# A change to a kernel

A Trainium2 kernel in raw Bass. Each change is traced through the code before it is run; then its result is given, and at the end why.

## The inputs

From the reference program:

~~~python
D_MODEL = 1024
BATCH = 1
SEQ = 256
DEPTH = 2
DEC_BATCH = 8
DEC_SEQ = 4
PAST_LEN = 1024
PAGE_SIZE = 128
N_EVEN = (DEPTH + 1) // 2
N_ODD = DEPTH // 2
H_A = 8
D_A = 64
Q_BLOCK = 128
MIX_A = H_A * D_A
H_B = 4
DK_B = 128
DV_B = 128
CONV_W = 4
DELTA_CHUNK = 64
CONV_DIM = H_B * (2 * DK_B + DV_B)
MIX_B = H_B * DV_B
MIX_EVEN = MIX_A + MIX_B
EVEN_WIDTHS = (MIX_A, MIX_A, MIX_A, H_A, CONV_DIM, H_B, H_B, MIX_B)
EVEN_PROJ = MIX_A * 3 + H_A + CONV_DIM + 2 * H_B + MIX_B
D_C = 2 * D_MODEL
H_C = 8
GD_C = D_C // H_C
CHUNK_C = 128
N_GROUPS = 4
EXPERTS_PER_GROUP = 8
N_EXPERTS = N_GROUPS * EXPERTS_PER_GROUP
TOP_K_INNER = 2
D_EXPERT = 256
EPS = 1e-6
kernel_name = 'fox_deltanet_gmlp_hmoe_step'
~~~

The reference program's inputs, by name, type and shape:

~~~text
x_prompt: float32 [1, 256, 1024]
x_sample: float32 [8, 4, 1024]
cache_k: float32 [1, 80, 128, 8, 64]
cache_v: float32 [1, 80, 128, 8, 64]
cache_logf: float32 [1, 80, 128, 8]
state_delta: float32 [1, 8, 4, 128, 128]
state_conv: float32 [1, 8, 3, 1536]
page_table: int32 [8, 8]
norm_mix: float32 [2, 1024]
norm_ffn: float32 [2, 1024]
norm_final: float32 [1024]
w_in_even: float32 [1, 1024, 3600]
w_out_even: float32 [1, 1024, 1024]
fox_forget_bias: float32 [1, 8]
dn_conv_w: float32 [1, 4, 1536]
dn_a_log: float32 [1, 4]
dn_dt_bias: float32 [1, 4]
dn_norm_w: float32 [1, 128]
w_in_odd: float32 [1, 1024, 4096]
gm_ln_w: float32 [1, 2048]
gm_ln_b: float32 [1, 2048]
gm_spatial_w: float32 [1, 8, 128, 128]
gm_spatial_b: float32 [1, 8, 128]
w_out_odd: float32 [1, 2048, 1024]
moe_router_group: float32 [2, 1024, 4]
moe_router_expert: float32 [2, 1024, 32]
moe_w_gate: float32 [2, 32, 1024, 256]
moe_w_up: float32 [2, 32, 1024, 256]
moe_w_down: float32 [2, 32, 256, 1024]
~~~

## The kernel

This version passes the check below. Parts that the changes do not touch are left out, as marked.

~~~python
from contextlib import ExitStack
import concourse.bass as bass
from concourse import mybir
F32 = mybir.dt.float32
I32 = mybir.dt.int32
ALU = mybir.AluOpType
ACT = mybir.ActivationFunctionType
AX = mybir.AxisListType
P = 128
D = 1024
KD = D // P
TP, NB, QS = 256, 8, 4
TS = NB * QS
T = TP + TS
# ... lines 15 to 19 left out
HB, DB = 4, 128
# ... lines 21 to 26 left out
NE = NG * EG
# ... lines 28 to 40 left out
MSLOTS, RSLOTS = 3 * QE, 20
# ... lines 42 to 49 left out
SEMS = """x_loaded small_loaded rest_loaded pagetab_loaded ss_done rms_done h_ready hT_ps hT_dve hT_act
# ... lines 51 to 57 left out
 dl_o_ps dl_o dl_osq dl_oss_ps dl_mixed dl_vexp dl_su_ps dl_su dl_st_out
  x_new ws_loaded ws_ps ws_done   gm_v_ps gm_v gm_u_ps gm_u gm_sum gm_sq
 gm_m_ps gm_m up_home rr_rows gm_o_ps rl_ps rl_sb rt_e4x rank_ps flag_ready meta_rdy
 p_rdy p_chain pw_rdy spb_ps spb_ev g_ps xgd xga gu_ps silu act t_ps at_ev dn_ps y_ev o_ps xadd
 hot_ps hot_act side_dve wd_half wd_last part_loaded part_ps
 rr_done  out_misc s0_stored dve_chain act_chain pool_chain """.split()
class Named(dict):
    __getattr__ = dict.__getitem__
def build(nc, t):
    ctx = ExitStack()
    with ctx:
# ... lines 69 to 71 left out
        s_w = [ctx.enter_context(nc.semaphore(f"w_slot{i}")) for i in range(RSLOTS)]
        s_k = [ctx.enter_context(nc.semaphore(f"k_slot{i}")) for i in range(4)]
        s_v = [ctx.enter_context(nc.semaphore(f"v_quad{i}")) for i in range(2)]
        ps = ctx.enter_context(nc.psum_tensor("ps", [P, 8, 512], F32))
# ... lines 76 to 78 left out
        arena = sb("arena", [P, RSLOTS * UNIT + 1441])
        ring = arena[:, 0:RSLOTS * UNIT].rearrange("p (s n) -> p s n", s=RSLOTS)
# ... lines 81 to 146 left out
        A = 10692
# ... lines 148 to 168 left out
        mixT = hT
        S0 = wk(0, NB * HB, P)
# ... lines 171 to 178 left out
        vexp = wk(A, NB, P)
# ... lines 180 to 190 left out
        k4, dq4 = wk(5632, P), wk(5760, TS)
# ... lines 192 to 208 left out
        M = (RSLOTS - SLOTS) * UNIT
# ... lines 210 to 222 left out
        homes = [(cst[:, 512:1536], 4), (work[:, M + 384:M + 1408], 4), (lfp[:, :, :, :].rearrange("p a b c -> p (a b c)"), 2),
# ... lines 224 to 228 left out
        for tile_, n_pieces in homes:
            for piece in range(n_pieces):
                HOMES.append((len(HOMES) // KD, len(HOMES) % KD, tile_[:, DE * piece:DE * (piece + 1)], tile_, piece, n_pieces))
# ... lines 232 to 283 left out
        def cview(u):
            return ring[:, u % SLOTS, :].rearrange("p (c d) -> p c d", c=2)
# ... lines 286 to 291 left out
        in_slot = [[w for p, w in enumerate(SEQ) if p % RSLOTS == sl and p not in (QE, QE + 1)] for sl in range(RSLOTS)]
        def place(what):
            sl = SEQ.index(what) % RSLOTS
# ... lines 295 to 315 left out
        def wait_moe(eng, layer, r, u):
            if isinstance(r, int) and u in AT_HOME:
                eng.wait_ge(s.up_home, 16 * len(homes) * (layer + 1))
            elif isinstance(r, int):
                wait_first(eng, layer, ("unit", u))
                if RSLOTS <= u < RSLOTS + QE:
# ... lines 322 to 391 left out
        def _(sp):
            for i, (r0, n) in enumerate(TOK):
# ... lines 394 to 409 left out
            def even_used(u):
# ... lines 411 to 414 left out
                else:
                    sp.wait_ge(s.gm_o_ps, 5)
            def odd_used(j):
                if j < 8:
                    sp.wait_ge(s.gm_v_ps, v_no("s0" if j < 4 else "s1"))
                elif j < 16:
                    sp.wait_ge(s.gm_u_ps, 2 * (j - 8) + 2)
                elif j < 23:
                    sp.wait_ge(s.w_used, 3 + j - 15)
                else:
                    sp.wait_ge(s.gm_o_ps, 10)
            def place_of(u, r=0):
                q, j = u // MSLOTS, u % MSLOTS
                if j >= 2 * QE:
                    return QE * q + j - 2 * QE
                return QE * q + [w for w in range(QE) if u in (gate_no(r, q, w), up_no(r, q, w))][0]
            def moe_load(layer, r, u, which=None):
                j = u % MSLOTS
                e = place_of(u, r)
                gates = [gate_no(r, u // MSLOTS, w) for w in range(QE)]
                m = WD if j >= 2 * QE else WG if u in gates else WU
                w = m[layer, e:e + 1] if which is None else m[layer, bass.ds(which, 1)]
                load(moe_slot(r, u), w.rearrange("e (p k) f -> p (e k f)", p=P))
            def down_cols(layer, u, which, part):
                sl, cs = moe_slot(0, u), DOWN_COLS[part]
                sp.dma_start(ring[:, sl, :].rearrange("p (c d) -> p c d", c=FT)[:, :, cs],
                             WD[layer, bass.ds(which, 1)].rearrange("e (p c) d -> p (e c) d", p=P)[:, :, cs])\
                    .then_inc((s_w[sl], s.wd_half, s.wd_last)[part], 16)
            def up_half(layer, u, which, hf):
                sl, cs = moe_slot(0, u), slice(UNIT // 2 * hf, UNIT // 2 * (hf + 1))
                sp.dma_start(ring[:, sl, cs], WU[layer, bass.ds(which, 1)].rearrange("e (p k) f -> p (e k f)", p=P)[:, cs])\
                    .then_inc(s.part_loaded if hf else s_w[sl], 16)
            def first_free(layer, u):
                old = u - RSLOTS
                q, j = old // MSLOTS, old % MSLOTS
                if old in [gate_no(0, 0, w) for w in range(QE)]:
                    sp.wait_ge(s.part_ps, 6 * layer + 4)
                elif j < 2 * QE:
                    sp.wait_ge(s.gu_ps, past(layer, 0, NQ, q + 1))
                else:
                    sp.wait_ge(s.dn_ps, past(layer, 0, NQ, q + 1))
                if place_of(old) == X_EXPERT:
                    sp.wait_ge(s.hot_ps, 4 * layer + (2 if j < 2 * QE else 3))
            def round_free(layer, r, u):
                q, j = u // MSLOTS, u % MSLOTS
                if j == 0:
# ... lines 461 to 470 stand in the diff
                        c0 = KD * e + k0 - at
                        sp.dma_start(tile_[:, DE * c0:DE * (c0 + k1 - k0)],
                                     WU[layer, e:e + 1].rearrange("e (p k) f -> p (e k f)", p=P)[:, DE * k0:DE * k1])\
                            .then_inc(s.up_home, 16)
            def fill_even():
                def over_weights(*us):
                    for u in us:
                        even_used(EVEN_UNITS - SLOTS + (u - EVEN_UNITS) % SLOTS)
                        moe_load(0, 0, in_slot[u][0][1])
                over_weights(2, 3, 4, 5)
                sp.wait_ge(s.dl_oss_ps, 1)
# ... lines 482 to 500 stand in the diff
                        odd_used(ODD_UNITS - SLOTS + u)
                        moe_load(1, 0, in_slot[u][0][1])
                sp.wait_ge(s.gm_sum, 6)
                for u in (14, 15):
                    moe_load(1, 0, u)
                over_weights(0)
                sp.wait_ge(s.gm_m, mix_no(NU - 1) + 1)
                for u in (11, 12, 13, 16):
                    moe_load(1, 0, u)
                sp.wait_ge(s.out_misc, 16 * 13)
                for u in (8, 9, 10):
                    moe_load(1, 0, u)
                over_weights(1, 2, 3)
                moe_load(1, 0, 17)
                over_weights(4, 5, 6, 7)
# ... lines 516 to 522 stand in the diff
                m = WD if j >= 2 * QE else WG if u in gates else WU
                sl, cs = moe_slot(0, u), slice(UNIT // 4 * qr, UNIT // 4 * (qr + 1))
                sp.dma_start(ring[:, sl, cs], m[layer, e:e + 1].rearrange("e (p k) f -> p (e k f)", p=P)[:, cs])\
                    .then_inc(s_w[sl] if qr == 3 else s.part_loaded, 16)
            def first_loads(layer):
                for qr in range(3):
                    sp.wait_ge(s.part_ps, 6 * layer + 1 + qr)
                    for u in range(RSLOTS, RSLOTS + QE):
                        refill_quarter(layer, u, qr)
                for u in range(RSLOTS, RSLOTS + QE):
                    first_free(layer, u)
                    refill_quarter(layer, u, 3)
                for u in range(RSLOTS + QE + len(AT_HOME), MOE_UNITS):
                    if u == MSLOTS * X_TURN + len(AT_HOME):
                        sp.wait_ge(s.flag_ready, layer + 1)
                    which = None
                    if u >= MSLOTS * X_TURN:
                        which = sp.value_load(perm[0:1, place_of(u):place_of(u) + 1], min_val=0, max_val=NE - 1)
                    first_free(layer, u)
                    if u < MOE_UNITS - 2 * QE:
                        moe_load(layer, 0, u, which)
                    elif u < MOE_UNITS - QE:
                        up_half(layer, u, which, 0)
                    else:
                        if u == MOE_UNITS - QE:
                            for v in range(MOE_UNITS - 2 * QE, MOE_UNITS - QE):
                                up_half(layer, v, sp.value_load(perm[0:1, place_of(v):place_of(v) + 1], min_val=0,
                                                                max_val=NE - 1), 1)
                        down_cols(layer, u, which, 0)
                for part in (1, 2):
                    for u in range(MOE_UNITS - QE, MOE_UNITS):
                        down_cols(layer, u, sp.value_load(perm[0:1, place_of(u):place_of(u) + 1], min_val=0, max_val=NE - 1),
                                  part)
            def odd_load(j):
                load(oslot(j), odd_src[j])
            def odd_first(r):
                sp.wait_ge(s.gu_ps, past(0, r, NQ, NQ))
                for j in range(SLOTS):
                    odd_load(j)
            def final_weights(r):
                sp.wait_ge(s.gu_ps, past(1, r, NQ, NQ))
                sp.dma_start(nfw, t["norm_final"].rearrange("(o d) -> o d", o=1).partition_broadcast(P))\
                    .then_inc(s.ws_loaded, 16)
# ... lines 566 to 608 left out
            sp.dma_start(S0[:, :, :], t["state_delta"][0].rearrange("b h k v -> k (b h) v")).then_inc(s.s0_loaded, 16)
            for layer in range(2):
# ... lines 611 to 615 left out
                with sp.If(more(sp, layer) > 0):
                    with sp.Fori(1, ROUNDS) as r:
                        for u in range(MOE_UNITS):
                            round_free(layer, r, u)
                            moe_load(layer, r, u)
# ... lines 621 to 646 left out
            for j, i in enumerate(ROWS_FIRST):
# ... lines 648 to 650 left out
                sp.dma_start(dst, htok[0:m, i, :]).then_inc(s.out_misc, 16)
            sp.wait_ge(s.out_misc, 16 * 16)
# ... lines 653 to 744 left out
            pool.wait_ge(s.vpage_free, 32)
            pool.wait_ge(s_k[2], 64 * 4)
            v_load(1, 1)
            pool.wait_ge(s.dl_t_ps, inv_no(6, 1))
            nc.gpsimd.memset(wqf, 0.0).then_inc(s.pool_chain, 1)
        @block.tensor
        def _(pe):
            mm = nc.tensor.matmul
            tr = nc.tensor.transpose
            def hT_copied(n, k):
                pe.wait_ge((s.hT_dve, s.hT_act)[k % 2], 4 * n + k // 2 + 1)
            def transpose_k(n, k, tiles=ROWS_FIRST):
                if k >= 4:
                    hT_copied(n, k - 4)
                for i in tiles:
                    last = tr(ps[:, x_bank(k), P * i:P * (i + 1)], x[:, i, k::KD], ident[:, :])
                if 1 in tiles:
                    last.then_inc(s.hT_ps, 1)
            def transpose_tile(src, j, late=()):
                for k in range(KD):
                    for jj in range(j + 1) if j == 2 and k in late else (j,):
                        if j < 2 and k in late:
                            continue
                        i = ROWS_FIRST[jj]
                        last = tr(ps[:, k, P * i:P * (i + 1)], src[:, i, k::KD], ident[:, :])
                    if j == 2:
                        last.then_inc(s.hT_ps, 1)
            def spin(bank, n):
                for _ in range(n):
                    mm(ps[:, bank, 0:2 * P], ident[:, :], cum[:, 0:2 * P], start=True, stop=True)
            def out_proj(j, c):
                if c == 0:
                    wait_even(pe, 14 + j)
                w = cview(14 + j)
                for i in range(2):
                    for hf in range(2):
                        mm(ps[:, 2 * i + hf, :], mixT[:, 2 * j + c, P * i:P * (i + 1)],
                           w[:, c, 512 * hf:512 * (hf + 1)],
                           start=(j == 0 and c == 0), stop=False)
                if c == 1:
                    for e in range(2):
                        for qr in range(4):
                            last = mm(ps[TS * qr:TS * (qr + 1), 4, 0:QC], mixT[:, 2 * j + e, TP:T],
# ... lines 788 to 799 stand in the diff
                                  w[:, e, 512 * (b % 2):512 * (b % 2 + 1)], start=False, stop=e == 1)
                    last.then_inc(stop_sem, 1)
            pe.wait_ge(s.pool_chain, ident_made)
            for _ in range(20):
                mm(ps[:, 0, 0:P], ident[:, :], ident[:, :], start=True, stop=True)
            for j in range(3):
                pe.wait_ge(s.h_ready, j + 1)
                transpose_tile(htok, j)
            def small():
                pe.wait_ge(s.pool_chain, consts_made)
                pe.wait_ge(s.small_loaded, 16 * SMALL)
                pe.wait_ge(s.fz_copied, 2)
                for k in range(KD):
                    g = k % QE
                    last = mm(ps[EC * g:EC * (g + 1), 4, 0:T], wsm[:, k, :], hT[:, k, :], start=k < QE, stop=k >= QE)
                last.then_inc(s.first_ps, 1)
                tr(ps[:, 6, 0:48], cwr[0:48, :], ident[0:48, 0:48]).then_inc(s.first_ps, 1)
                for c in range(NCT):
                    last = tr(ps[:, 5, 24 * c:24 * (c + 1)], scin[0:24, P * c:P * (c + 1)], ident[0:24, 0:24])
                last.then_inc(s.first_ps, 1)
            def small_sums():
                pe.wait_ge(s.fz_copied, 4)
                for i, (r0, m) in enumerate(TOK):
                    last = mm(ps[0:m, 7, 16 * i:16 * i + 16], fzT[:, r0:r0 + m], fold[:, :], start=True, stop=True)
                last.then_inc(s.first_ps, 1)
            def norm_sums(bank, src, heads, done):
                for j in range(heads):
                    g, e = j % QE, j // QE
                    last = mm(ps[EC * g:EC * (g + 1), bank, 0:T], osel[:, 1 - e:EC + 1 - e], src[:, j, :],
                              start=e == 0, stop=j + QE >= heads)
                last.then_inc(done, 1)
            def norm_row(j):
                return bc(ident[:, EC * (j % QE) + j // QE:EC * (j % QE) + j // QE + 1], [P, P])
            def to_rows(src, i, bank):
                r0, m = TOK[i]
                for c in range(4):
                    last = tr(ps[0:m, bank, P * c:P * (c + 1)], src[:, c, r0:r0 + m], ident[:, :])
                last.then_inc(s.kv_ps, 1)
            for c in range(28):
                if c % 2 == 0:
                    wait_even(pe, c // 2)
                if c >= 4:
                    pe.wait_ge(s.proj_done, c - 3)
# ... lines 843 to 894 left out
            def pa_scores(h):
# ... lines 896 to 904 left out
                for qb, c0, nk in ((0, 0, P), (1, P, TP)):
                    last = mm(b[:, c0:c0 + nk], qkT[o:o + 64, pr, P * qb:P * (qb + 1)], qkT[o:o + 64, 4 + pr, 0:nk],
# ... lines 907 to 1140 left out
            for i, (r0, m) in enumerate(TOK):
# ... lines 1142 to 1148 left out
                    last = mm(ps[:, bank, P * h:P * (h + 1)], kdt[:, i, h, :], wv[:, i, h, :], start=True, stop=True)
                last.then_inc(s.dl_s_ps, 1)
            def from_states():
                for w in range(2):
                    for b in range(NB):
                        for h in range(HB):
                            last = mm(ps[TS * h:TS * (h + 1), 5 - w, 0:P], wqz[:, 2 * h + w, TS * b:TS * (b + 1)],
                                      S0[:, HB * b + h, :], start=b == 0, stop=b == NB - 1)
                return last
            pe.wait_ge(s.dl_w, 6)
            state_step(0, 2)
            pe.wait_ge(s.dl_qdec, 1)
            pe.wait_ge(s.s0_loaded, 16)
            from_states().then_inc(s.dl_s_ps, 1)
            pe.wait_ge(s.dl_s, 1)
            for h in range(HB):
                last = mm(ps[:, 3, P * h:P * (h + 1)], wkT[:, 1, h, :], Sp[:, 0, h, :], start=True, stop=True)
            last.then_inc(s.dl_s_ps, 1)
            pe.wait_ge(s.dl_s, 3)
            state_step(1, 2)
            def o_prompt(h):
                b = ps[:, 6 + h % 2, :]
                if h >= 2:
                    pe.wait_ge(s.dl_o, h - 1)
                for i in range(2):
                    mm(b[:, P * i:P * (i + 1)], wv[:, i, h, :], dQK[:, i, h, :], start=(i == 0), stop=False,
                       skip_group_check=True)
                mm(b[:, P:TP], Sp[:, 0, h, :], cv[:, h, P:TP], start=False, stop=False, skip_group_check=True)
            def o_sample(h):
                o, hs = ps[:, 6 + h % 2, TP:T], slice(TS * h, TS * (h + 1))
                mm(o, q4[hs, :], ident[hs, hs], start=False, stop=False, skip_group_check=True)
                mm(o, v4[hs, :], dq4[hs, :], start=False, stop=True, skip_group_check=True).then_inc(s.dl_o_ps, 1)
            o_prompt(0)
            o_prompt(1)
            pe.wait_ge(s.dl_w, 7)
            o_sample(0)
            o_sample(1)
            for h in (2, 3):
                o_prompt(h)
                o_sample(h)
            def broadcast(h):
                mm(ps[:, (5, 6, 7, 5)[h], 0:T], norm_row(h), osr[:, :], start=True,
# ... lines 1191 to 1200 stand in the diff
            pe.wait_ge(s.dl_osq, 1)
            norm_sums(6, osq, HB, s.dl_oss_ps)
            out_proj(0, 1)
            out_proj(1, 0)
            pe.wait_ge(s.dl_rms, 4)
            for h in range(3):
                broadcast(h)
# ... lines 1208 to 1225 stand in the diff
                    transpose_k(n, k, ROWS_FIRST[0:2])
                pe.wait_ge(s.x_new, 3 * n)
                pe.wait_ge(s.pool_chain, consts_made + layer + 1)
                for j in range(0, KD + 2, 2):
                    for k in (j, j + 1):
                        if k < KD:
                            transpose_k(n, k, ROWS_FIRST[2:] if k < EARLY else ROWS_FIRST)
                    for k in (j - 2, j - 1):
                        if k >= 0:
                            hT_copied(n, k)
                            last = mm(ps[0:36, 4, 0:T], wr[:, layer, k, :], hT[:, k, :], start=k == 0, stop=k == KD - 1)
                last.then_inc(s.rl_ps, 1)
                pe.wait_ge(s.rl_sb, 3 * layer + 2)
                for i in range(3):
                    last = tr(ps[:, 5, 36 * i:36 * i + 36], lgT[0:36, P * i:P * (i + 1)], ident[0:36, 0:36])
                last.then_inc(s.rl_ps, 1)
                rk = ps[:, 4, 0:3 * NE].rearrange("p (t e) -> p t e", t=3)
                mm(rk, one[0:1, :], bc(esr[0:1, :].rearrange("p (o e) -> p o e", o=1), [1, 3, NE]), start=True, stop=False,
                   skip_group_check=True)
                spin(0, 14)
                pe.wait_ge(s.rt_e4x, 2 * layer + 1)
                mm(rk[:, 0:2, :], ut, ohs[:, 0:2, :], start=False, stop=False, skip_group_check=True)
                mm(rk[:, 2, :], ut[0:TS, :], ohs[0:TS, 2, :], start=False, stop=False, skip_group_check=True)
                mm(rk[:, 1:3, :], one, bc(ohs[:, 0:1, :], [P, 2, NE]), start=False, stop=False, skip_group_check=True)
                mm(rk[:, 2, :], one, ohs[:, 1, :], start=False, stop=True, skip_group_check=True).then_inc(s.rank_ps, 1)
                for j in range(3):
                    n_ = TOK[j][1]
                    last = mm(ps[:, 1, 0:NE], one[0:n_, :], ohs[0:n_, j, :], start=j == 0, stop=j == 2)
                last.then_inc(s.rank_ps, 1)
                spin(0, 4)
                def round_(r, part, ask=None):
                    def W(sm_, per, n):
                        pe.wait_ge(sm_, past(layer, r, per, n))
                    first = isinstance(r, int)
                    def gather(q, ks):
                        for k in ks:
                            if k == 0:
                                W(s.p_rdy, NQ, q + 1)
                                if q == NQ - 1:
                                    rows_taken(q - 1)
                                elif q >= 2:
                                    W(s.xadd, 5 * NQ, 5 * (q - 1))
# ... lines 1268 to 1314 left out
                    def spread():
                        pe.wait_ge(s.meta_rdy, 2 * layer + 2)
                        rows_taken(1)
                        for a, src in enumerate((sp1, sp2, w1, w2)):
# ... lines 1319 to 1398 left out
                    def hot_in():
                        pe.wait_ge(s.side_dve, 4 * layer + 1)
                        rows_taken(X_TURN)
                        for i, (r0, m) in enumerate(TOK):
# ... lines 1403 to 1537 left out
            for ev in V_ORDER:
# ... lines 1539 to 1550 left out
                if ev == V_ORDER[1]:
                    pe.wait_ge(s.rr_rows, 1)
                    for i, (r0, m) in enumerate(TOK):
# ... lines 1554 to 1629 left out
            out_last(uT, oview(23), NU - 2, s.gm_o_ps)
            moe(1, 3)
        @block.scalar
        def _(act):
# ... lines 1634 to 1661 left out
            def norm_stats(n_):
                for j, i in enumerate(ROWS_FIRST):
                    act.wait_ge(s.x_new, 3 * (n_ - 1) + j + 1)
# ... lines 1665 to 1674 left out
            for j, i in enumerate(ROWS_FIRST):
# ... lines 1676 to 1723 left out
            def store_rows(i):
                r0, m = TOK[i]
                for nm, src in (("k", ktok), ("v", vtok)):
# ... lines 1727 to 1730 left out
                    act.dma_start(dst, src[0:m, i, :]).then_inc(s.out_misc, 16)
                dst = t["logf_prompt"][0, 0, r0:r0 + m] if i < 2 else t["logf_sample"][0].rearrange("b l h -> (b l) h")
                act.dma_start(dst, lf[0:m, i, :]).then_inc(s.out_misc, 16)
# ... lines 1734 to 1736 left out
            for h in range(HA):
# ... lines 1738 to 1740 left out
                for qb, c0, nk in ((0, 0, P), (1, P, TP)):
                    j = 2 * h + qb
                    act.wait_ge(s.pa_max, 2 * h + 2)
                    A_(pP[:, h % 2, c0:c0 + nk], b[:, c0:c0 + nk], ACT.Exp, bias=pmax[:, j:j + 1],
# ... lines 1745 to 1759 left out
            act.dma_start(t["conv_sample"][0].rearrange("b w c -> (b w) c"), cst[0:24, :]).then_inc(s.out_misc, 16)
            act.dma_start(t["conv_prompt"][0, 0], cst[24:27, :]).then_inc(s.out_misc, 16)
            def k_tile(m):
                act.wait_ge(s.kt_ps, m + 1)
                if m == 4:
                    act.wait_ge(s.out_misc, 16 * 11)
# ... lines 1766 to 1796 left out
                act.wait_ge(s.dl_tok_ps, j + 1)
                A_((ktok if j % 2 == 0 else vtok)[0:m, i, :], ps[0:m, row_bank_of(j), :], ACT.Copy).then_inc(s.dl_tok, 1)
            rows_copied(3)
            act.wait_ge(s.sa_o_ps, 4)
            for e in range(2):
                dst = mixT[64 * e:64 * e + 64, 0:NPAIR, TP + 16:TP + 32].rearrange("p c (b q) -> p c b q", b=4)
                for c in range(NPAIR):
                    src = ps[64 * e:64 * e + 64, 5, P * c:P * (c + 1)].rearrange("p (b j) -> p b j", b=4)
                    last = A_(dst[:, c], src[:, :, 8 * c + 4 * e:8 * c + 4 * e + 4], ACT.Copy)
                last.then_inc(s.sa_o, 1)
            rows_copied(4)
            rows_copied(5)
            act.wait_ge(s.dl_tok, 6)
            act.wait_ge(s.dl_scaled, 1)
            for i in range(3):
                m = TOK[i][1]
                for h in range(HB):
                    A_(kbe[0:m, i, h, :], kdt[0:m, i, h, :], ACT.Copy, scale=bex[0:m, i, h:h + 1])
                    A_(vb[0:m, i, h, :], vb[0:m, i, h, :], ACT.Copy, scale=beta[0:m, i, h:h + 1])
            act.wait_ge(s.dl_cols, 2)
            for i in range(3):
                m = TOK[i][1]
                for h in range(HB):
                    last = A_(kdt[:, i, h, :] if i < 2 else k4[TS * h:TS * (h + 1), :], kdt[0:m, i, h, :], ACT.Copy,
                              scale=kdc[0:m, i, h:h + 1])
            last.then_inc(s.dl_scaled, 1)
            for i in range(3):
                act.wait_ge(s.dl_w_ps, i + 1)
                src = ps[:, 2 * i + 1, :].rearrange("p (h c) -> p h c", h=HB)
                if i < 2:
                    A_(wkT[:, i], src, ACT.Copy).then_inc(s.dl_w, 1)
                else:
                    act.wait_ge(s.pool_chain, consts_made + 3)
                    A_(wqd[:, :, 0, :, 0:QS], src[:, :, 0:TS].rearrange("p h (b q) -> p h b q", q=QS), ACT.Copy).then_inc(s.dl_w, 1)
            act.wait_ge(s.dl_s_ps, 2)
            A_(q4, ps[:, 4, 0:P], ACT.Copy).then_inc(s.dl_w, 1)
            for h in range(HB):
                act.wait_ge(s.dl_o_ps, h + 1)
                A_(oT[:, h, :], ps[:, 6 + h % 2, 0:T], ACT.Copy).then_inc(s.dl_o, 1)
            act.wait_ge(s.dl_o, HB)
            A_(osq[:, :, :], oT[:, :, :], ACT.Square).then_inc(s.dl_osq, 1)
            act.wait_ge(s.dl_oss_ps, 1)
# ... lines 1839 to 1846 stand in the diff
                A_(lgT[0:36, 0:T], ps[0:36, 4, 0:T], ACT.Copy).then_inc(s.rl_sb, 1)
                for i in (2, 0, 1):
                    scale_rows(n_, i)
                act.wait_ge(s.rt_e4x, 2 * layer + 2)
                A_(e5, d5, ACT.Exp).then_inc(s.rl_sb, 1)
                def round_(r, part, ask=None):
                    first = isinstance(r, int)
                    def W(sm_, per, n):
                        act.wait_ge(sm_, past(layer, r, per, n))
                    def rows_in(q):
                        if first and q == 1:
                            act.wait_ge(s.meta_rdy, 2 * layer + 2)
                        for k in range(1, KD, 2):
                            W(s.g_ps, KD * NQ, KD * q + k + 1)
                            w = P + EC if first and q == X_TURN else P
                            A_(xgT[q % 2][:, k, 0:w], ps[:, row_bank(k), 0:w], ACT.Copy, scale=nw[:, n_, k:k + 1])\
                                .then_inc(s.xga, 1)
                    def turn(q):
                        if q == NQ - 2:
                            rows_in(q + 1)
                        W(s.gu_ps, NQ, q + 1)
                        if q:
                            W(s.act, NQ, q)
                        A_(sg, ps[:, q % 2, 0:DE], ACT.Silu).then_inc(s.silu, 1)
                        if first and q == X_TURN:
                            act.wait_ge(s.hot_ps, 4 * layer + 2)
                            A_(hot_sg, ps[:, (X_TURN + 1) % 2, 0:DE // QE], ACT.Silu).then_inc(s.hot_act, 1)
                        W(s.t_ps, NQ, q + 1)
                        A_(avT, ps[:, 2, 0:FT * P].rearrange("p (f c) -> p f c", f=FT), ACT.Copy)\
                            .then_inc(s.at_ev, 1)
                        if q < NQ - 2:
                            rows_in(q + 1)
                        if first and q == NQ - 1:
                            act.wait_ge(s.part_ps, 6 * layer + 5)
                        else:
                            W(s.dn_ps, NQ, q + 1)
                        A_(ysb[0], ps[:, 3, :], ACT.Copy).then_inc(s.y_ev, 1)
                        if first and q == NQ - 1:
                            W(s.dn_ps, NQ, q + 1)
                            A_(y_cols(slice(768, 1024)), ps[:, 2, 0:QC], ACT.Copy).then_inc(s.y_ev, 1)
                        if first and q == 0:
                            for a in (0, 2):
# ... lines 1889 to 1905 left out
                def opening(ready):
                    A_(fz1[:, 0:1], epsb, ACT.Sqrt)
                    for j, i in enumerate(ROWS_FIRST):
# ... lines 1909 to 1919 left out
                with act.If(again[0] > 0):
# ... lines 1921 to 1924 left out
                    opening(lambda j: act.wait_ge(s.x_new, 6 * layer + 6))
# ... lines 1926 to 1949 left out
            for c in range(NU):
# ... lines 1951 to 1961 left out
                if c == NU // 2:
                    act.wait_ge(s.gm_sum, 6)
                    act.dma_start(t["chunk_v"][0].rearrange("b l c -> (b l) c"), vrow[0:TS, 2, :]).then_inc(s.out_misc, 16)
            act.wait_ge(s.gm_o_ps, 10)
            moe(1, 3)
        @block.vector
        def _(dve):
# ... lines 1969 to 1997 left out
            for j, i in enumerate(ROWS_FIRST):
# ... lines 1999 to 2022 left out
            for i, (r0, m) in enumerate(TOK):
# ... lines 2024 to 2097 left out
            for h in range(HA + 2):
                if h < HA:
                    dve.wait_ge(s.pa_s_ps, h + 1)
                    for qb, c0, nk in ((0, 0, P), (1, P, TP)):
                        j = 2 * h + qb
                        V.tensor_reduce(pmax[:, j:j + 1], ps[:, h % 2, c0:c0 + nk], AX.X, ALU.max, negate=True)\
                            .then_inc(s.pa_max, 1)
                    for qb, c0, nk in ((0, 0, P), (1, P, TP)):
# ... lines 2106 to 2108 left out
                        V.tensor_scalar(pP[:, h % 2, c0:c0 + nk], pP[:, h % 2, c0:c0 + nk], pinv[:, j:j + 1], None,
# ... lines 2110 to 2113 left out
                if h >= 2:
                    g, o = h - 2, 64 * (h % 2)
                    dve.wait_ge(s.pa_o_ps, h - 1)
                    V.tensor_copy(mixT[o:o + 64, g // 2, 0:TP], ps[o:o + 64, 4 + g % 2, 0:TP]).then_inc(s.pa_o, 1)
# ... lines 2118 to 2122 left out
            def k_tile(m):
                dve.wait_ge(s.kt_ps, m + 1)
                if m == 5:
                    dve.wait_ge(s.out_misc, 16 * 11)
# ... lines 2127 to 2160 left out
            for grp in range(2):
# ... lines 2162 to 2183 left out
                for e in range(2):
                    dst = mixT[64 * e:64 * e + 64, 0:NPAIR, TP:TP + 16].rearrange("p c (b q) -> p c b q", b=4)
# ... lines 2186 to 2248 left out
                    .then_inc(s.dl_t, 1)
            dve.wait_ge(s.dl_t, 2 + 2 * inv_no(5, 1))
            for i in range(2):
                V.tensor_tensor(cv[:, 0:HB, P * i:P * (i + 1)], cv[:, 0:HB, P * i:P * (i + 1)], eR[:, i], ALU.mult)
            dve.wait_ge(s.pool_chain, consts_made + 3)
            V.tensor_tensor(wqd[:, :, 1, :, 0:QS], cv[:, 0:HB, TP:T].rearrange("p h (b q) -> p h b q", q=QS),
                            eR[:, 2, :, 0:TS].rearrange("p h (b q) -> p h b q", q=QS), ALU.mult).then_inc(s.dl_qdec, 1)
            hv = lambda b: ps[:, b, :].rearrange("p (h c) -> p h c", h=HB)
            for i in range(3):
                m = TOK[i][1]
                dve.wait_ge(s.dl_w_ps, i + 1)
                V.tensor_copy(wv[0:m, i], hv(2 * i)[0:m]).then_inc(s.dl_w, 1)
            dve.wait_ge(s.dl_s_ps, 1)
            V.tensor_copy(Sp[:, 0], hv(2)).then_inc(s.dl_s, 1)
            dve.wait_ge(s.dl_s_ps, 2)
            for h in range(HB):
                last = V.tensor_tensor(v4[TS * h:TS * (h + 1), :], wv[0:TS, 2, h, :], ps[TS * h:TS * (h + 1), 5, 0:P],
                                       ALU.subtract)
            last.then_inc(s.dl_s, 1)
            dve.wait_ge(s.dl_s_ps, 3)
            V.tensor_tensor(wv[:, 1], wv[:, 1], hv(3), ALU.subtract).then_inc(s.dl_s, 1)
            ch(V.tensor_tensor(Sp[:, 1], Sp[:, 0], bc(eR[:, 1, :, P - 1:P], [P, HB, P]), ALU.mult))
            dve.wait_ge(s.dl_s_ps, 4)
            V.tensor_tensor(Sp[:, 1], Sp[:, 1], hv(2), ALU.add).then_inc(s.dl_st_out, 1)
            dve.wait_ge(s.dl_s, 2)
            for b in range(NB):
                V.tensor_scalar(vexp[:, b, :], v4, bsel[:, b:b + 1], None, ALU.mult).then_inc(s.dl_vexp, 1)
            S04 = S0.rearrange("p (b h) e -> p b h e", h=HB)
            for h in range(HB):
                last = V.tensor_tensor(S04[:, :, h, :], S04[:, :, h, :],
                                       bc(eR[:, 2, h, QS - 1:TS:QS].rearrange("p (b o) -> p b o", o=1), [P, NB, P]),
                                       ALU.mult)
            ch(last)
            dve.wait_ge(s.dl_o, HB)
            V.scalar_tensor_tensor(gT, oT, onw, gT, ALU.mult, ALU.mult)
            dve.wait_ge(s.dl_rms, 3)
            V.reciprocal(osr[:, :], osr[:, :]).then_inc(s.dl_rms, 1)
            dve.wait_ge(s.dl_rms, 4)
            for h in range(HB):
                dve.wait_ge(s.dl_oss_ps, 2 + h)
                V.tensor_tensor(mixT[:, 4 + h, :], gT[:, h, :], ps[:, (5, 6, 7, 5)[h], 0:T], ALU.mult).then_inc(s.dl_mixed, 1)
            for j in range(8):
# ... lines 2291 to 2297 stand in the diff
                    xs = x[0:TS, 2, QC * qr:QC * (qr + 1)]
                    last = V.tensor_tensor(xs, xs, ps[TS * qr:TS * (qr + 1), 4, 0:QC], ALU.add)
                last.then_inc(s.x_new, 1)
                for b in range(4):
                    dve.wait_ge(s.gm_o_ps, 5 * n + b + 2)
                    xs = x[:, b // 2, 512 * (b % 2):512 * (b % 2 + 1)]
                    last = V.tensor_tensor(xs, xs, ps[:, b, :], ALU.add)
                    if b % 2:
                        last.then_inc(s.x_new, 1)
            add_out(0)
            def moe(layer, n_):
                hT_even(n_)
                dve.wait_ge(s.out_misc, 16 * 12)
                V.memset(lgT[0:36, T:3 * P], 0.0).then_inc(s.rl_sb, 1)
                inverse(n_, 1, 0, 3)
                rv4 = bc(rev[:, NE - NG:NE].rearrange("p (o c) -> p o c", o=1), [P, 3, NG])
                rv8 = bc(rev[:, NE - EG:NE].rearrange("p (o g e) -> p o g e", o=1, g=1), [P, 3, NG, EG])
                def over_groups(ap):
                    return bc(ap.rearrange("p t (g o) -> p t g o", o=1), [P, 3, NG, EG])
                dve.wait_ge(s.rl_ps, 2 * layer + 2)
                V.tensor_reduce(m4, lg4, AX.X, ALU.max)
                ch(V.tensor_reduce(v12[:, :, 0, :], groups(lg8), AX.X, ALU.max))
                V.tensor_tensor(groups(eqa), groups(lg8), over_groups(v12[:, :, 0, :]), ALU.is_equal)
                ch(V.tensor_tensor(eq4, lg4, bc(m4, [P, 3, NG]), ALU.is_equal))
                V.tensor_tensor(groups(eqa), groups(eqa), rv8, ALU.mult)
                ch(V.tensor_tensor(eq4, eq4, rv4, ALU.mult))
                V.tensor_reduce(mg, groups(eqa), AX.X, ALU.max)
                ch(V.tensor_reduce(mr, eq4, AX.X, ALU.max))
                V.tensor_tensor(groups(oh1), groups(eqa), over_groups(mg), ALU.is_equal)
                ch(V.tensor_tensor(oh4, eq4, bc(mr, [P, 3, NG]), ALU.is_equal))
                ch(V.scalar_tensor_tensor(lem, oh1, -2.0 * BIG, lg8, ALU.mult, ALU.add))
                V.tensor_reduce(v12[:, :, 1, :], groups(lem), AX.X, ALU.max)
                ch(V.tensor_tensor(groups(oh1), groups(oh1), over_groups(oh4), ALU.mult))
                ch(V.tensor_tensor(groups(eqa), groups(lem), over_groups(v12[:, :, 1, :]), ALU.is_equal))
                ch(V.tensor_tensor(groups(eqa), groups(eqa), rv8, ALU.mult))
                ch(V.tensor_reduce(mg, groups(eqa), AX.X, ALU.max))
                ch(V.tensor_tensor(groups(oh2), groups(eqa), over_groups(mg), ALU.is_equal))
                ch(V.tensor_tensor(groups(oh2), groups(oh2), over_groups(oh4), ALU.mult))
                V.tensor_tensor(ohs, oh1, oh2, ALU.add).then_inc(s.rt_e4x, 1)
                V.tensor_tensor(d5[:, :, 0:NG], lg4, bc(m4, [P, 3, NG]), ALU.subtract)
                ch(V.tensor_tensor(vp, v12, bc(oh4.rearrange("p t (a g) -> p t a g", a=1), [P, 3, 2, NG]), ALU.mult))
                ch(V.tensor_reduce(vs, vp, AX.X, ALU.add))
                ch(V.tensor_tensor(d5[:, :, NG:NG + 1], vs[:, :, 1, :], vs[:, :, 0, :], ALU.subtract))
                dve.wait_ge(s.rr_done, rms_no(n_) + 1)
                for i, (r0, m) in enumerate(TOK):
# ... lines 2343 to 2389 left out
                def round_(r, part, ask=None):
# ... lines 2391 to 2445 left out
                    def hot_places():
                        ch(V.tensor_scalar(hot_code, code[:, 0:EC], hcd, None, ALU.add))
                        for i, (r0, m) in enumerate(TOK):
# ... lines 2449 to 2452 left out
                        for i, (r0, m) in enumerate(TOK):
# ... lines 2454 to 2456 left out
                        for i, (r0, m) in enumerate(TOK):
# ... lines 2458 to 2460 left out
                        for i, (r0, m) in enumerate(TOK):
# ... lines 2462 to 2542 left out
                def opening():
# ... lines 2544 to 2546 left out
                    else:
                        dve.wait_ge(s.ws_loaded, 80)
                        for j, i in enumerate(ROWS_FIRST):
# ... lines 2550 to 2556 left out
                with dve.If(again[0] > 0):
# ... lines 2558 to 2563 left out
                    V.memset(cwc[:, 0:1], 0.0).then_inc(s.x_new, 3)
                    opening()
                with dve.Else():
                    round_(0, "end")
                    V.memset(cwc[:, 0:1], 0.0).then_inc(s.x_new, 3)
# ... lines 2569 to 2572 left out
            for i, (r0, m) in enumerate(TOK):
# ... lines 2574 to 2592 left out
            for i, (r0, m) in enumerate(TOK):
# ... lines 2594 to 2599 left out
            for i, (r0, m) in enumerate(TOK):
# ... lines 2601 to 2630 left out
OUTS = [("y_prompt", (1, TP, D)), ("y_sample", (NB, QS, D)), ("k_prompt", (1, 1, TP, HA, DA)),
        ("v_prompt", (1, 1, TP, HA, DA)), ("logf_prompt", (1, 1, TP, HA)), ("delta_prompt", (1, 1, HB, DB, DB)),
        ("conv_prompt", (1, 1, CW - 1, NCT * P)), ("k_sample", (1, NB, QS, HA, DA)), ("v_sample", (1, NB, QS, HA, DA)),
        ("logf_sample", (1, NB, QS, HA)), ("delta_sample", (1, NB, HB, DB, DB)),
# ... lines 2635 to 2650 left out
~~~

## The check

Each version is built for the chip and then run in the instruction-level simulator with its race detector on. The run must end, and the outputs must be finite and agree with the reference within bounds. A version can fail by a data race, a semaphore race, a deadlock, NaN or inf, wrong values, a read of memory that it has not written, or a refusal by the build. The simulator fills memory that was never written with NaN and refuses most reads of bytes that still belong to an earlier tile. The race detector takes semaphore waits and drains, with what follows from them, as order. Queue order serves between TensorE's matmuls and transposes, except in the row-tile case below; on another engine it does not order a compute instruction's write after an earlier compute instruction's read, whatever the distance. It also counts as data races, when nothing orders them, two engines on one PSUM bank and 32-partition quadrant, reads included; two matmuls from different row tiles of one tiling mode into one bank and quadrant; and two Pool instructions in which different Q7 cores both read or both write the same 16 partitions, the cores being counted from each operand's start partition. A wait on an engine's compute instruction covers its earlier compute instructions. Most reads of SBUF or PSUM bytes last written under another tensor's name are refused, padding included.

## Change 1, to the kernel above

~~~diff
--- before.py
+++ after.py
@@ -461,10 +461,9 @@
                     sp.wait_ge(s.gu_ps, past(layer, r, NQ, q))
                 if j == 2 * QE or u == 0:
                     sp.wait_ge(s.dn_ps, past(layer, r, NQ, q))
-            def homes_load(layer):
-                for i, (tile_, n_pieces) in enumerate(homes):
-                    if i == len(homes) - 1:
-                        sp.wait_ge(s.rl_ps, 2 * layer + 1)
+            def homes_load(layer, which):
+                for i in which:
+                    tile_, n_pieces = homes[i]
                     at = sum(n for _, n in homes[:i])
                     for e in range(at // KD, (at + n_pieces - 1) // KD + 1):
                         k0, k1 = max(at - KD * e, 0), min(at + n_pieces - KD * e, KD)
@@ -482,19 +481,23 @@
                 sp.wait_ge(s.dl_vexp, NB)
                 for u in (14, 15, 16, 17):
                     moe_load(0, 0, u)
-                over_weights(6, 7, 0)
+                over_weights(6, 7)
+                sp.wait_ge(s.dl_mixed, HB)
+                sp.wait_ge(s.out_misc, 16 * 12)
+                for u in range(18, RSLOTS):
+                    moe_load(0, 0, u)
+                homes_load(0, range(len(homes) - 1))
+                over_weights(0)
                 sp.wait_ge(s.dl_su, 8)
                 for u in (10, 11, 12, 13):
                     moe_load(0, 0, u)
+                sp.wait_ge(s.s0_stored, 16)
+                moe_load(0, 0, 8)
                 over_weights(1)
-                sp.wait_ge(s.x_new, 3)
-                sp.wait_ge(s.out_misc, 16 * 12)
-                for u in range(18, RSLOTS):
-                    moe_load(0, 0, u)
-                sp.wait_ge(s.s0_stored, 16)
-                for u in (8, 9):
-                    moe_load(0, 0, u)
-                homes_load(0)
+                sp.wait_ge(s.s0_stored, 32)
+                moe_load(0, 0, 9)
+                sp.wait_ge(s.rl_ps, 1)
+                homes_load(0, range(len(homes) - 1, len(homes)))
             def fill_odd():
                 def over_weights(*us):
                     for u in us:
@@ -516,7 +519,7 @@
                 sp.wait_ge(s.x_new, 9)
                 for u in range(18, RSLOTS):
                     moe_load(1, 0, u)
-                homes_load(1)
+                homes_load(1, range(len(homes)))
             def refill_quarter(layer, u, qr):
                 q, j, e = u // MSLOTS, u % MSLOTS, place_of(u)
                 gates = [gate_no(0, q, w) for w in range(QE)]
@@ -788,12 +791,14 @@
                                       w[:, e, QC * qr:QC * (qr + 1)],
                                       start=(j == 0 and e == 0), stop=False)
                     last.then_inc(s.w_used, 1)
-            def out_last(lhs, w, c0, stop_sem):
+            def out_last(lhs, w, c0, stop_sem, between=()):
                 for e in range(2):
                     for qr in range(4):
                         last = mm(ps[TS * qr:TS * (qr + 1), 4, 0:QC], lhs[:, c0 + e, TP:T],
                                   w[:, e, QC * qr:QC * (qr + 1)], start=False, stop=e == 1)
                 last.then_inc(stop_sem, 1)
+                for j in between:
+                    state_change(j)
                 for b in range(4):
                     for e in range(2):
                         last = mm(ps[:, b, :], lhs[:, c0 + e, P * (b // 2):P * (b // 2 + 1)],
@@ -1191,10 +1196,10 @@
                    stop=True).then_inc(s.dl_oss_ps, 1)
             def state_change(j):
                 q, h = j // HB, j % HB
-                if j >= 2:
-                    pe.wait_ge(s.dl_su, j - 1)
+                if j >= 3:
+                    pe.wait_ge(s.dl_su, j - 2)
                 hs = slice(TS * h, TS * (h + 1))
-                mm(ps[:, 6 + j % 2, :], k4[hs, :], vexp[hs, 4 * q:4 * q + 4, :], start=True,
+                mm(ps[:, 5 + j % 3, :], k4[hs, :], vexp[hs, 4 * q:4 * q + 4, :], start=True,
                    stop=True).then_inc(s.dl_su_ps, 1)
             pe.wait_ge(s.dl_st_out, 1)
             out_proj(0, 0)
@@ -1208,18 +1213,16 @@
             out_proj(1, 1)
             pe.wait_ge(s.dl_mixed, 3)
             broadcast(3)
+            out_proj(2, 0)
             pe.wait_ge(s.dl_vexp, NB)
-            state_change(0)
-            state_change(1)
             pe.wait_ge(s.dl_mixed, HB)
-            out_proj(2, 0)
-            state_change(2)
-            state_change(3)
+            for j in range(3):
+                state_change(j)
             out_proj(2, 1)
-            for j in range(4, 8):
+            for j in range(3, 6):
                 state_change(j)
             wait_even(pe, 17)
-            out_last(mixT, cview(17), 6, s.gm_o_ps)
+            out_last(mixT, cview(17), 6, s.gm_o_ps, (6, 7))
             def moe(layer, n):
                 pe.wait_ge(s.x_new, 3 * n - 1)
                 for k in range(EARLY):
@@ -1839,8 +1842,12 @@
             A_(osr[:, :], ps[:, 6, 0:T], ACT.Sqrt, scale=1.0 / DB, bias=epsb).then_inc(s.dl_rms, 1)
             act.wait_ge(s.dl_st_out, 1)
             act.dma_start(t["delta_prompt"][0, 0].rearrange("h k v -> k h v"), Sp[:, 1]).then_inc(s.out_misc, 16)
-            act.wait_ge(s.dl_su, 8)
-            act.dma_start(t["delta_sample"][0].rearrange("b h k v -> k (b h) v"), S0[:, :, :]).then_inc(s.s0_stored, 16)
+            for q in range(2):
+                act.wait_ge(s.dl_su, HB * (q + 1))
+                if q:
+                    act.wait_ge(s.s0_stored, 16)
+                act.dma_start(t["delta_sample"][0, 4 * q:4 * q + 4].rearrange("b h k v -> k (b h) v"),
+                              S0[:, 4 * HB * q:4 * HB * (q + 1), :]).then_inc(s.s0_stored, 16)
             def moe(layer, n_):
                 norm_stats(n_)
                 act.wait_ge(s.rl_ps, 2 * layer + 1)
@@ -2291,7 +2298,7 @@
                 q, h = j // HB, j % HB
                 dve.wait_ge(s.dl_su_ps, j + 1)
                 V.tensor_tensor(S04[:, 4 * q:4 * q + 4, h, :], S04[:, 4 * q:4 * q + 4, h, :],
-                                ps[:, 6 + j % 2, :].rearrange("p (b e) -> p b e", b=4), ALU.add).then_inc(s.dl_su, 1)
+                                ps[:, 5 + j % 3, :].rearrange("p (b e) -> p b e", b=4), ALU.add).then_inc(s.dl_su, 1)
             def add_out(n):
                 dve.wait_ge(s.gm_o_ps, 5 * n + 1)
                 for qr in range(4):
~~~

### Trace

1. The diff, hunk by hunk.
- `homes_load(layer, which)`: takes an index range. The inner `sp.wait_ge(s.rl_ps, 2 * layer + 1)` before the last home is deleted.
- `fill_even`: slots 18, 19 and all homes but the last move ahead of slot 0. Slot 8 is gated by `s0_stored` 16, slot 9 by 32, and the last home by `rl_ps` 1.
- `fill_odd`: `homes_load(1, range(len(homes)))`.
- `out_last`: gains `between`, which runs `state_change` after the sample product.
- `state_change`: banks 5, 6, 7 by `5 + j % 3`, with a wait on `dl_su` of `j - 2` from j = 3.
- PE order: `out_proj(2, 0)` comes first, then changes 0-2, `out_proj(2, 1)`, 3-5, and 6, 7 inside `out_last`.
- ACT: the `delta_sample` store is cut in two by batch halves.
- DVE: reads bank `5 + j % 3`.

2. PSUM rotation. `state_change(0)` writes bank 5, last used by `broadcast(3)` (tuple `(5, 6, 7, 5)`) and read by DVE in the fourth `mixT` multiply. PE waits `s.dl_mixed` at HB = 4 first, which also covers the reads of banks 6 and 7. j = 3 reuses bank 5 and waits `dl_su` 1, which is the add of j = 0. j = 5 reuses bank 7 and waits 3, the add of j = 2. j = 7 reuses bank 6 and waits 5, the add of j = 4. Does DVE read the same bank? `5 + j % 3` stands on both sides. Three slots with lag j - 2 are exact.

3. Do banks 5-7 meet the projection's banks? `out_proj` and `out_last` write banks 0-3 and 4 only. The accumulation groups open there are in other banks, so a `start=True` in bank 5, 6 or 7 clears nothing of theirs. After `out_last`, `moe` first waits `x_new` at 3n - 1 = 2, which DVE raises only after all eight state adds in its program. The later transposes into banks 5-7 are therefore ordered.

4. Could PE and DVE deadlock? PE issues the sample part of `out_last` (`gm_o_ps` 1), then changes 6 and 7, waiting on `dl_su` 4 and 5. DVE runs adds 0-7 before `add_out(0)`, and those adds need only `dl_su_ps`. Adds 0-5 are fed before `out_last`, so 4 and 5 are reachable. Add 6 needs change 6, which needs only add 3. No cycle forms. The other printed call of `out_last` passes the empty default.

5. The split store. Changes 0-3 have q = 0 and add into `S04[:, 0:4, h]`, flat rows 0-15. The first DMA reads `S0[:, 0:16, :]` after `dl_su` 4. Changes 4-7 write rows 16-31, read after `dl_su` 8. The DRAM side is `[0, 0:4]` and `[0, 4:8]`: 4 batches x 4 heads = 16 rows each, so shapes agree. DVE writes to rows 16-31 during the first store touch other bytes. ACT waits `s0_stored` 16 before issuing the second store, so 16 can only mean that the first has fully landed, in line with the one-DMA-at-a-time semaphore rule of the Trainium skill's "DMA: Bandwidth & Descriptors".

6. Slots 8 and 9. `M = (RSLOTS - SLOTS) * UNIT`, so the work area begins at ring slot SLOTS. With SLOTS = 8 and UNIT = 2048 (an expert matrix of 8 x 256 columns), `S0 = wk(0, 32 x 128)` fills slots 8 and 9, one half each. `moe_load(0, 0, 8)` follows `s0_stored` 16 and `moe_load(0, 0, 9)` follows 32. Both overwrites are ordered.

7. Slots 10-13 contain `k4` (offset 5632, slot 10) and `vexp` (10692 to 11715, slot 13). `sp.wait_ge(s.dl_su, 8)` still precedes them, and each add follows its matmul.

8. Slots 18, 19 and the early homes lose `x_new` 3 and get `dl_mixed` 4 plus `out_misc` 192. Who still reads work data after `dl_mixed` 4? PE reads `k4`, `vexp`, `mixT` and the even weights. DVE reads `S0` and `x`. ACT stores `S0`. `Sp` is read by the `delta_prompt` store, covered by `out_misc` at 12 x 16 (nine row stores, two conv, this one). `eR`, `gT`, `osr` and `oT` have their last printed readers before the fourth `dl_mixed`. The allocation of 18, 19 and some homes is left out, but before `moe` no printed late reader falls outside this list.

9. Does the new SP order stall? The wait on `dl_mixed` needs no load from `fill_even`, and the slot 0 and 1 waits depend on even units already in place. The `s0_stored` 32 and `rl_ps` 1 waits depend on ACT, PE and DVE, whose layer-0 router work needs no expert unit. No cycle is seen.

10. Now the deleted wait. Before, each layer waited `rl_ps` 2 * layer + 1 ahead of the last home: 1 for layer 0, 3 for layer 1. Layer 0 now has `sp.wait_ge(s.rl_ps, 1)` ahead of the last index. Layer 1 calls `homes_load(1, range(len(homes)))` with no such wait. The last one SP performs is `sp.wait_ge(s.x_new, 9)`.

11. What does `x_new` 9 cover? `add_out(0)` gives 3, the layer-0 `moe` memset brings 6, and the odd layer's `add_out` brings 9. That is the moment `moe(1, 3)` starts its final transposes, the copies into `hT`, and the products `mm(ps[0:36, 4, 0:T], wr[:, layer, k, :], hT[:, k, :])`. Only the last of these raises `rl_ps` to 3. So `x_new` 9 orders the home's DMA behind none of the remaining copies and router reads.

12. Which tile is the last home? Its line is left out. A wait beyond `x_new` on the router product points to a tile in use through that product and free afterwards. In the printed code the main such tile is `hT`, aliased as `mixT`: 8 x 288 columns, written by both copy engines and read by PE for the router. It is consistent that the early move in layer 0 excludes exactly this home, since `mixT` is still read by `out_last` there. A tile such as `wr[:, 0]` would be dead as router weights in layer 1, but it holds only about one 256-column piece, so it is the weaker reading.

13. Does another line close it for layer 1? `out_last(uT, ...)` and `gm_o_ps` 10 lie before `x_new` 9. The loads of slots 18 and 19 on SP only issue; they do not wait for PE. The load into that tile can therefore land while ACT and DVE write `hT` and PE reads it. The detector needs only the missing order.

14. Weighing. Banks, state halves and layer-0 loads are ordered. The layer-1 last home lost its only printed guard, and the unordered access exists on every schedule if that home is `hT` or another router operand. The forecast is a data race in SBUF between the SP load of the last home and the second MoE's router stage. The residual doubt is the unseen `homes` entry.

Verdict before the run: it fails with a data race (chance of passing: 21 in 100).

### Result

The version passed the check. It also gave the right result on a Trainium2 chip.

## Why change 1 passed

A near version failed with a semaphore race:

~~~text
SemaphoreRace: SP (I-1046) waits for semaphore $226 s0_stored >= 16, which can be met by Activation (I-14289) (incremented it to 16) and also by Activation (I-14291) (incremented it to 32): on hardware the wait may pass after either.
~~~

From that version to this one:

~~~diff
--- before.py
+++ after.py
@@ -1845,4 +1845,6 @@
             for q in range(2):
                 act.wait_ge(s.dl_su, HB * (q + 1))
+                if q:
+                    act.wait_ge(s.s0_stored, 16)
                 act.dma_start(t["delta_sample"][0, 4 * q:4 * q + 4].rearrange("b h k v -> k (b h) v"),
                               S0[:, 4 * HB * q:4 * HB * (q + 1), :]).then_inc(s.s0_stored, 16)
~~~

The place most easily broken is the split `delta_sample` store. Both halves increment `s.s0_stored` by 16, and SP acts on the intermediate value: `sp.wait_ge(s.s0_stored, 16)` frees slot 8, where rows 0 to 15 of `S0` lie, before `moe_load(0, 0, 8)` overwrites it.

With both stores in flight, part of the 16 could come from the second store while the first is still reading. The near version lacked `if q:` with `act.wait_ge(s.s0_stored, 16)`. Its message says SP's wait for 16 "can be met by Activation (I-14289)" and "also by Activation (I-14291)".

The added wait holds back the second store until the first has counted in full, so 16 has one meaning. SP's `sp.wait_ge(s.s0_stored, 32)` then guards slot 9. The rule is in the message and in the Trainium skill's "DMA: Bandwidth & Descriptors": two DMAs in flight should not share a semaphore whose intermediate value is used.

The other exposed edit drops the `rl_ps` wait before the last home in layer 1. The pass shows that `sp.wait_ge(s.x_new, 9)` and the waits before it suffice there. Layer 0 keeps `sp.wait_ge(s.rl_ps, 1)`. A last home that the layer-0 router reads and the layer-1 router does not, likely `wr[:, 0]`, fits both facts.

The trace in hindsight. Step 12 went wrong: "the main such tile is `hT`". It picked a tile by size and called the alternative "the weaker reading" because it holds about one piece. No printed line requires more: `homes` entries carry their own `n_pieces`.

The printed reads distinguish the candidates. The router uses `wr[:, layer, k, :]`, so the layer-0 part, KD x 36 = 288 columns, holds one piece of 256. As router weights it is live until `rl_ps` 1 and dead throughout layer 1. That matches a layer-0-only guard exactly, while `hT` would need the guard in both layers.

Step 11 is true of `hT` and of the layer-1 router weights, but it becomes a fault only through step 12. Step 13 falls with step 12: its conclusion that the load can land while ACT and DVE write `hT` holds only if the last home is `hT`, and the race detector reported no such access. Step 14 then called the access unordered on every schedule, conditional on that identity, and set the forecast by it. The pass refutes it.

Step 5 was right about the line the near version lacked. The recounts of twelve `out_misc` stores and of slots 8, 9, 10 and 13 hold.

To carry over. When one DMA is split into two on the same semaphore and a consumer waits on the halfway value, check that the second is issued only after a wait for the first's full count, or is ordered after the consumer's wait. When a guard is kept for one layer and dropped for another, check which candidate buffers are indexed by layer before calling the dropped guard a race.
